# A change to a kernel

A Trainium2 kernel in Tile. Each change is traced through the code before it is run; then its result is given, and at the end why.

## The inputs

From the reference program:

~~~python
D_MODEL = 1024
BATCH = 1
SEQ = 2048
DEPTH = 1
DEC_BATCH = 8
DEC_SEQ = 16
PAST_LEN = 2048
CHUNK = 64
A_HEADS = 4
A_DK = 128
A_DV = 128
A_WIDTH = A_HEADS * A_DV
CONV_W = 4
B_HEADS = 8
B_DH = 64
B_WIDTH = B_HEADS * B_DH
BAND_CHUNKS = 8
BAND_PAST = BAND_CHUNKS * CHUNK
REL_MAX = 4 * CHUNK
REL_SIZE = REL_MAX + CHUNK
MIX_WIDTH = A_WIDTH + B_WIDTH
D_FF = 4 * D_MODEL
EPS = 1e-6
QA = 0
KA = QA + A_HEADS * A_DK
VA = KA + A_HEADS * A_DK
GA = VA + A_WIDTH
BA = GA + A_WIDTH
AA = BA + A_HEADS
QB = AA + A_HEADS
KB = QB + B_WIDTH
VB = KB + B_WIDTH
IN_COLS = VB + B_WIDTH
CONV_CH = GA - QA
kernel_name = "hybrid_gdn_chunkband_stream_step"
_drawn_inputs = setup_inputs
def setup_inputs(seed: int = 0) -> dict:
    key = jax.random.key(seed)
    ks = jax.random.split(key, 24)
    f32 = jnp.float32
    def nrm(k, shape, s):
        return jax.random.normal(k, shape, f32) * s
    band_len = min(BAND_PAST, PAST_LEN)
    dt = jnp.exp(jax.random.uniform(ks[16], (DEPTH, A_HEADS), f32, math.log(1e-3), math.log(1e-1)))
    return {
        "x_prompt": nrm(ks[0], (BATCH, SEQ, D_MODEL), 1.0),
        "x_sample": nrm(ks[1], (DEC_BATCH, DEC_SEQ, D_MODEL), 1.0),
        "state_conv": nrm(ks[2], (DEPTH, DEC_BATCH, CONV_W - 1, CONV_CH), 1.0),
        "state_gdn": nrm(ks[3], (DEPTH, DEC_BATCH, A_HEADS, A_DK, A_DV), 0.5),
        "cache_k_band": nrm(ks[4], (DEPTH, DEC_BATCH, band_len, B_HEADS, B_DH), 1.0),
        "cache_v_band": nrm(ks[5], (DEPTH, DEC_BATCH, band_len, B_HEADS, B_DH), 1.0),
        "c_prompt": nrm(ks[6], (BATCH, D_MODEL), 1.0),
        "c_sample": nrm(ks[7], (DEC_BATCH, D_MODEL), 1.0),
        "w_mod": nrm(ks[8], (DEPTH, D_MODEL, 6 * D_MODEL), D_MODEL ** -0.5),
        "b_mod": nrm(ks[9], (DEPTH, 6 * D_MODEL), 0.01),
        "norm1_g": 1.0 + nrm(ks[10], (DEPTH, D_MODEL), 0.1),
        "norm2_g": 1.0 + nrm(ks[11], (DEPTH, D_MODEL), 0.1),
        "w_in": nrm(ks[12], (DEPTH, D_MODEL, IN_COLS), D_MODEL ** -0.5),
        "conv_w": nrm(ks[13], (DEPTH, CONV_W, CONV_CH), CONV_W ** -0.5),
        "a_log": jnp.log(jax.random.uniform(ks[14], (DEPTH, A_HEADS), f32, 1.0, 16.0)),
        "dt_bias": dt + jnp.log(-jnp.expm1(-dt)),
        "gdn_norm_g": 1.0 + nrm(ks[15], (DEPTH, A_DV), 0.1),
        "qn_g": 1.0 + nrm(ks[17], (DEPTH, B_DH), 0.1),
        "kn_g": 1.0 + nrm(ks[18], (DEPTH, B_DH), 0.1),
        "rel_bias": nrm(ks[19], (DEPTH, B_HEADS, REL_SIZE), 0.5),
        "w_out": nrm(ks[20], (DEPTH, MIX_WIDTH, D_MODEL), MIX_WIDTH ** -0.5),
        "w_up": nrm(ks[21], (DEPTH, D_MODEL, D_FF), D_MODEL ** -0.5),
        "w_down": nrm(ks[22], (DEPTH, D_FF, D_MODEL), D_FF ** -0.5),
    }
def setup_inputs(seed=0):
    import zlib
    import numpy as np
    out = dict(_drawn_inputs(seed))
    spreads = {}
    factors = {'b_mod': 2.961, 'qn_g': 8.0, 'rel_bias': 3.622}
    for name, (base, spread) in spreads.items():
        noise = np.random.default_rng([zlib.crc32(name.encode()), seed]).standard_normal(out[name].shape)
        drawn = base * np.exp(spread * noise) if base else spread * noise
        out[name] = __import__('jax').numpy.asarray(drawn.astype(out[name].dtype))
    for name, factor in factors.items():
        out[name] = (out[name] * factor).astype(out[name].dtype)
    return out
~~~

## The kernel

This version passes the check below. Parts that the changes do not touch are left out, as marked.

~~~python
from contextlib import ExitStack
import concourse.bass as bass
import concourse.tile as tile
from concourse import mybir
from concourse.masks import make_identity
from concourse._compat import with_exitstack
F32 = mybir.dt.float32
F32R = mybir.dt.float32r
AF = mybir.ActivationFunctionType
ALU = mybir.AluOpType
AX = mybir.AxisListType.X
P = 128
D = 1024
KT = 8
SEQ = 2048
NTILE = 16
SMP = 16
NB = 8
SL = 16
AH = 4
BH = 8
DH = 64
FF = 4096
QB0 = 2056
GA0 = 1536
REL = 320
EXT = 768
# ... lines 28 to 39 stand in the diff
    return bass.AP(tensor=ap.tensor, offset=ap.offset, ap=dims)
def dram_ap(ap, offset, dims):
    return bass.AP(tensor=ap.tensor, offset=ap.offset + offset, ap=[list(d) for d in dims])
class Trunk:
    def __init__(self, ctx, tc, ins, outs):
        self.ctx, self.tc, self.nc = ctx, tc, tc.nc
        self.i, self.o = ins, outs
        nc = self.nc
        self.const = ctx.enter_context(tc.tile_pool(name="const", bufs=1))
        self.wp = ctx.enter_context(tc.tile_pool(name="wp", bufs=1))
        self.small = ctx.enter_context(tc.tile_pool(name="small", bufs=1))
        self.gp = ctx.enter_context(tc.tile_pool(name="psg", bufs=GP, space=bass.MemoryType.PSUM))
        d = lambda name, shape, dt=F32: nc.dram_tensor(name, shape, dt).ap()
        self.s_gate = d("s_gate", (2, 1 + NB, D))
        self.s_ext = d("s_ext", (BH, EXT))
        self.s_oa = d("s_oa", (NTILE + 1, P, 4, P))
        self.s_ob = d("s_ob", (NTILE + 1, P, 4, P))
        self.s_A = d("s_A", (len(BLOCKS1), 4, AH, 4, 32, 32))
        self.s_U = d("s_U", (len(BLOCKS1), 4, AH, 4, 32, 32))
        self.s_kt, self.s_vt, self.s_sg = (d(n, (NTILE + 1, P, AH * P)) for n in ("s_kt", "s_vt", "s_sg"))
        self.s_bias = d("s_bias", (BH, P, 640))
        self.s_bs = d("s_bs", (BH, SL, 528))
        self.s_kv = d("s_kv", (BH, P, NTILE, 2, P))
        self.s_q = d("s_q", (NTILE + 1, P, BH * DH))
        self.s_kn = d("s_kn", (P, BH * DH))
# ... lines 65 to 68 left out
    def tt(self, out, in0, in1, op, eng=None):
        (eng or self.nc.vector).tensor_tensor(out, in0, in1, op)
    def ts(self, out, in0, s1, op0, s2=None, op1=None, eng=None):
        e = eng or self.nc.vector
        if s2 is None:
            e.tensor_scalar(out, in0, s1, None, op0)
        else:
            e.tensor_scalar(out, in0, s1, s2, op0, op1)
    def act(self, out, in_, func, **kw):
        self.nc.scalar.activation(out, in_, func, **kw)
# ... lines 79 to 86 left out
    def split(self, hi, lo, src, lo_eng=None):
        self.nc.scalar.copy(hi, src)
        self.tt(lo, src, hi.bitcast(F32), ALU.subtract, eng=lo_eng)
    def later(self, fn, lag=1):
        self.deferred.append([lag, fn])
    def queue(self, gen, steps, key=None, lane=0):
        self.lanes[lane].append((key, gen))
# ... lines 94 to 97 left out
    def lane_step(self, lane):
        q = self.lanes[lane]
        while q:
# ... lines 101 to 103 left out
            q.pop(0)
        self.pending[lane] = 0
    def fill_step(self):
        for lane in (2, 1, 0):
            self.lane_step(lane)
    def drain_to(self, key):
        while any(k == key for q in self.lanes for k, _ in q):
            self.fill_step()
    def drain(self):
        while any(self.lanes):
            self.fill_step()
    def tick(self, cost=0):
        if any(self.lanes):
            self.fill_acc += cost * self.fill_rate
            while self.fill_acc >= 1.0:
                self.fill_acc -= 1.0
                self.fill_step()
# ... lines 121 to 129 left out
    def mm3(self, out, lh, ll, rh, rl, first, last):
        mm = self.nc.tensor.matmul
        mm(out, lh, rh, start=first, stop=False)
# ... lines 133 to 159 left out
    def constants(self):
        nc, c = self.nc, self.const
        self.ident = c.tile([P, P], F32, name="ident")
        make_identity(nc, self.ident)
        self.identr = c.tile([P, P], F32R, name="identr")
        nc.scalar.copy(self.identr, self.ident)
        self.sel = c.tile([P, 1 + NB], F32, name="sel")
        self.tt(self.sel, self.ident[:, 0:1 + NB], self.ident[:, 32:33 + NB], ALU.add)
        for g in (64, 96):
            self.tt(self.sel, self.sel, self.ident[:, g:g + 1 + NB], ALU.add)
# ... lines 170 to 174 left out
    def norm_rstd(self, ss, n, scale, name):
        t = self.small.tile([P, n], F32, tag="rstd", name=name, bufs=4)
        self.ts(t, ss, scale, ALU.mult, EPS, ALU.add)
        self.powr(t, t, -0.5)
        return t
    def modulation_start(self, first, tiles, p0):
        nc, i = self.nc, self.i
        R = 1 + NB
        self.modT = self.const.tile([P, 4, KT, R], F32, name="modT")
        self.cT = self.p1.tile([P, KT, 32], F32, name="cT")
# ... lines 185 to 194 stand in the diff
                nc.sync.dma_start(gains[8:16], i["norm2_g"][0].rearrange("(a b) -> a b", b=P))
                rows = p0.tile([P, 2, D], F32, name="rows")
                nc.gpsimd.memset(rows, 0.0)
                for k, sec in enumerate(dict.fromkeys(c[0] for c in first)):
                    nc.sync.dma_start(rows[0:R, k], dram_ap(i["b_mod"], sec * D, [[0, R], [1, D]]))
        th = p0.tile([P, D], F32, name="cth")[0:R]
        self.act(th, crow, AF.Tanh, scale=0.5)
        self.ts(crow, crow, 0.5, ALU.mult)
        self.stt(crow, th, 1.0, crow, ALU.add, ALU.mult)
        pt = self.pa.tile([P, 512], F32, tag="pa", name="pt")
        for k in range(KT):
            nc.tensor.transpose(pt[:, k * R:(k + 1) * R], crow[:, k * P:(k + 1) * P], self.ident[0:R, 0:R])
        nc.vector.memset(self.cT, 0.0)
        nc.vector.tensor_copy(self.cT[:, :, 0:R], pt[:, 0:KT * R].rearrange("p (k r) -> p k r", r=R))
        self.rowT = self.const.tile([P, 16], F32, name="rowT")
        pr = self.pa.tile([P, 512], F32, tag="pa", name="ptr")
# ... lines 211 to 232 stand in the diff
            rv = self.mod_load(*c, self.hp.tile([P, D], F32, tag="x", name="rawx", bufs=self.nx))
            self.later(lambda: self.mod_chunk(*c, rv), 2)
    def mod_load(self, sec, q, u, raw):
        c0 = sec * D + q * 256
        rv = raw.rearrange("p (a b) -> p a b", a=4)
        self.nc.sync.dma_start(rv, self.i["w_mod"][0][u * 512:(u + 1) * 512, c0:c0 + 256].rearrange("(k p) c -> p k c", p=P))
        return rv
    def mod_mm(self, ps, rv, u, first, last):
        for j in range(4):
            self.nc.tensor.matmul(ps[32 * j:32 * j + 32], self.cT[:, 4 * u + j], rv[:, j], start=first, stop=last)
    def mod_chunk(self, sec, q, u, rv):
        nc, i = self.nc, self.i
        R = 1 + NB
        if u == 0:
            self.mrow = self.cp.tile([P, 256], F32, tag="mrow", name="mrow", bufs=1)
            nc.gpsimd.memset(self.mrow, 0.0)
            nc.sync.dma_start(self.mrow[0:R], dram_ap(i["b_mod"], sec * D + q * 256, [[0, R], [1, 256]]))
        row = self.mrow
        ps = self.pa.tile([P, 512], F32, tag="pa", name="mps")[:, 0:256]
        self.mod_mm(ps, rv, u, True, True)
        self.tt(row, row, ps, ALU.add)
        if u:
            self.mod_finish(sec, q, row, self.pa, "pa")
    def mod_finish(self, sec, q, row, pool, tag):
        nc = self.nc
        R = 1 + NB
        kind, idx = (("sh", 0), ("sc", 1), ("g", 0), ("sh", 2), ("sc", 3), ("g", 1))[sec]
        pt = pool.tile([P, 512], F32, tag=tag, name="ptm")
        if kind == "g":
            nc.tensor.matmul(pt[0:R, 0:256], self.sel, row, start=True, stop=True)
            nc.vector.tensor_copy(row[0:R], pt[0:R, 0:256])
            nc.sync.dma_start(self.s_gate[idx, :, q * 256:(q + 1) * 256], row[0:R])
            return
        for j in range(2):
            nc.tensor.matmul(pt[:, j * R:(j + 1) * R], row[:, j * P:(j + 1) * P], self.sel, start=True, stop=True)
        pv = pt[:, 0:2 * R].rearrange("p (k r) -> p k r", r=R)
        m = self.modT[:, idx, 2 * q:2 * q + 2]
        if kind == "sc":
            g0 = (0 if idx == 1 else 8) + 2 * q
            self.stt(m, pv, 1.0, bcast(self.rowT[:, g0:g0 + 2], 2, R), ALU.add, ALU.mult)
        else:
            nc.vector.tensor_copy(m, pv)
    def x_src(self, t):
# ... lines 276 to 313 stand in the diff
            x = self.hp.tile([P, D], F32, tag="x", name="x", bufs=self.nx)
            nc.sync.dma_start(x, self.x_src(t))
        mv = self.small.tile([P, 2], F32, tag="bmv", name="bmv", bufs=2)
        if st is None:
            st = self.small.tile([P, 2, 6], F32, tag="bst", name="bst", bufs=NT2)
            for u in range(2):
                nc.vector.bn_stats(st[:, u], x[:, u * 512:(u + 1) * 512])
        nc.vector.bn_aggr(mv, st)
        ss = self.small.tile([P, 1], F32, tag="ss", name="ss", bufs=4)
        self.stt(ss, mv[:, 0:1], mv[:, 0:1], mv[:, 1:2], ALU.mult, ALU.add)
        r = self.norm_rstd(ss, 1, 1.0, "r")
        if self.inplace:
            self.act(x, x, AF.Copy, scale=r)
            return x
        xn = self.xnp.tile([P, D], F32, tag=self.xntag, name="xn", bufs=self.nxn)
        self.ts(xn, x, r, ALU.mult)
        return xn
    def phase1_consts(self):
# ... lines 332 to 338 left out
        def blockdiag(t):
            v = t.rearrange("p (b s) -> p b s", s=SL)
            sel(v, [[-SL, NB], [0, SL]], 0, 1)
            sel(v, [[SL, NB], [0, SL]], SL - 1, -1)
# ... lines 343 to 357 left out
        sel(bm, [[-SL, NB]], 0, 1)
        sel(bm, [[SL, NB]], SL - 1, -1)
        self.bm8 = bm
        self.gdng = c.tile([P, 1], F32, name="gdng")
        nc.sync.dma_start(self.gdng, dram_ap(i["gdn_norm_g"], 0, [[1, P], [1, 1]]))
        self.ts(self.gdng, self.gdng, 0.5, ALU.mult)
        self.qkg = c.tile([P, 2, DH], F32, name="qkg")
        nc.sync.dma_start(self.qkg[:, 0], dram_ap(i["qn_g"], 0, [[0, P], [1, DH]]))
        nc.sync.dma_start(self.qkg[:, 1], dram_ap(i["kn_g"], 0, [[0, P], [1, DH]]))
        self.ts(self.qkg[:, 0], self.qkg[:, 0], DH ** -0.5, ALU.mult)
        self.alog = c.tile([P, AH], F32, name="alog")
        self.dtb = c.tile([P, AH], F32, name="dtb")
        nc.sync.dma_start(self.alog, dram_ap(i["a_log"], 0, [[0, P], [1, AH]]))
# ... lines 371 to 394 stand in the diff
            w = self.cw[:, c, j:j + 1]
            if j == 0:
                self.act(y, src, AF.Copy, scale=w)
            else:
                self.stt(y, src, w, y, ALU.mult, ALU.add)
    def proj_a(self, tiles, hT, nxt=()):
        nc = self.nc
        n = len(tiles)
        T = n * P
        smp = SMP in tiles
# ... lines 405 to 410 left out
        def gates(half):
            xs = [] if half else [self.normed(None, t) for t in nxt]
            m = 256 + 8 * half
            ws = self.wslices("w_in", 0, GA0 + 256 * half, m, KT, 4)
            for j, tl in enumerate(tiles):
                tmps = self.load_a(nxt[j], xs[j], 0, 1) if j < len(xs) else None
                ps = self.gp.tile([P, 512], F32, tag="g", name="psg")
                for k in range(KT):
                    wh, wl = ws[k]
                    self.mm3(ps[:, 0:m], hT[:, k, 0, j * P:(j + 1) * P], hT[:, k, 1, j * P:(j + 1) * P], wh, wl,
# ... lines 421 to 423 left out
                self.act(th, ps[:, 0:256], AF.Tanh, scale=0.5)
# ... lines 425 to 429 left out
                if tmps:
                    self.load_b(j, tmps)
            for j in range(len(tiles), len(xs)):
                self.load_b(j, self.load_a(nxt[j], xs[j], 0, 1))
        gates(1)
        for h in range(AH):
            kq = self.bp.tile([P, 2, self.nt * P], F32, tag="kq", name="kq", bufs=8)
            blk["kq"].append(kq)
            for sec in (1, 0, 2):
                c = sec * 4 + h
                ws = self.wslices("w_in", 0, c * P, P, KT, KT)
                ps = self.gp.tile([P, 512], F32, tag="g", name="psq")
                pc = ps[:, 4:4 + T]
                for k in range(KT):
                    wh, wl = ws[k]
                    mm = nc.tensor.matmul
                    mm(pc, wh, hT[:, k, 0, 0:T], start=(k == 0), stop=False)
                    mm(pc, wh, hT[:, k, 1, 0:T], start=False, stop=False)
                    mm(pc, wl, hT[:, k, 0, 0:T], start=False, stop=(k == KT - 1))
                self.tick(24 * T)
                dst = kq[:, 1 - sec] if sec < 2 else self.cp.tile([P, self.nt * P], F32, tag="vT", name="vT", bufs=2)
# ... lines 451 to 455 left out
                if smp:
                    pres = self.cp.tile([P, NB, 3 + SL], F32, tag="pres", name="pres", bufs=2)
                    hs = self.hists[:, c].rearrange("p (b w) -> p b w", w=3)
                    pv = pc[:, Tp:T].rearrange("p (b s) -> p b s", s=SL)
                    nc.scalar.copy(pres[:, :, 0:3], hs)
                    nc.scalar.copy(pres[:, :, 3:], pv)
                    nc.scalar.copy(hs, pv[:, :, SL - 3:])
                    self.conv(y[:, Tp:T].rearrange("p (b s) -> p b s", s=SL), pres, c, P, sub=True)
# ... lines 464 to 472 left out
    def qkv_out(self, c, dst, tiles, ssq, ssk):
        nc = self.nc
        n, T, sec, h = len(tiles), len(tiles) * P, c // 4, c % 4
        pt = self.pa.tile([P, 512], F32, tag="pa", name="ptq")
        for j in range(n):
            nc.tensor.transpose(pt[:, j * P:(j + 1) * P], dst[:, j * P:(j + 1) * P], self.ident)
        if sec:
            st = self.cp.tile([P, self.nt * P], F32, tag="kvw", name="kvw", bufs=2)
            nc.scalar.copy(st[:, 0:T], pt[:, 0:T])
            dram = self.s_kt if sec == 1 else self.s_vt
            for j, tl in enumerate(tiles):
                nc.sync.dma_start(dram[tl][:, h * P:(h + 1) * P], st[:, j * P:(j + 1) * P])
        if sec == 2:
# ... lines 486 to 488 left out
        nc.vector.tensor_reduce((ssk if sec else ssq)[:, 0:n, h:h + 1],
# ... lines 490 to 493 left out
        S = [P, self.nt, AH]
# ... lines 495 to 511 left out
        self.act(u, u, AF.Exp, scale=-1.0)
# ... lines 513 to 531 left out
            ps = self.ps.tile([P, 512], F32, tag="ps", name="psd")
# ... lines 533 to 543 left out
    def tmp(self, tag, bufs=1):
        return self.tp.tile([P, 512], F32, tag=tag, name=tag, bufs=bufs)
    def psum(self, name):
        return self.ps.tile([P, 512], F32, tag="ps", name=name)
# ... lines 548 to 626 left out
        self.tt(g4(Ds), g4(E), bcast(strict, 1, AH), ALU.mult, eng=self.nc.gpsimd)
        self.tt(g4(E), g4(E), bcast(incl, 1, AH), ALU.mult)
        return E, Ds
    def gdn_pair(self, blk, j, E, Ds, bi):
        nc, g4 = self.nc, self.g4
        cs = slice(j * P, (j + 1) * P)
        A = g4(self.tmp("A", self.nA))
        for hp in range(2):
# ... lines 635 to 639 left out
            pv = pk.rearrange("p (u a i) -> p u a i", u=2, a=2)
# ... lines 641 to 648 left out
    def solve32(self, n, bi):
        nc = self.nc
        nb = 16 * n
        Z = self.hp.tile([P, D], F32, tag="big", name="Z", bufs=2).rearrange("p (j i) -> p j i", i=32)
# ... lines 653 to 657 left out
        T = self.tmp("Ds").rearrange("p (m i) -> p m i", m=16)
# ... lines 659 to 675 left out
    def gdn_inverse(self, tiles, A):
# ... lines 677 to 679 left out
        big = self.hp.tile([P, D], F32, tag="big", name="TW", bufs=2).rearrange("p (j h i) -> p j h i", j=4, h=AH)
        TW = {j: big[:, n] for n, j in enumerate(js)}
# ... lines 682 to 711 left out
    def gdn_c1(self, blk, j, X):
        g4, mm = self.g4, self.nc.tensor.matmul
        cs = slice(j * P, (j + 1) * P)
# ... lines 715 to 727 left out
        py = self.psum("pY")
# ... lines 729 to 770 left out
        self.act(oT, pt, AF.Copy, scale=self.gdng)
        nc.sync.dma_start(self.s_oa[tl], g4(oT))
    def gdn_sample(self, blk, j, U, ld, qk, prev):
# ... lines 774 to 776 left out
        cs = slice(j * P, (j + 1) * P)
# ... lines 778 to 783 left out
        for h in range(AH + 1):
# ... lines 785 to 790 left out
            if h < AH:
                nsb = self.sample_state(h + 1) if h + 1 < AH else None
                ps = self.psum("psS")
                pv = ps[:, 0:256].rearrange("p (b a s) -> p b a s", a=2, s=SL)
# ... lines 795 to 806 left out
        ps = self.psum("psg8")
# ... lines 808 to 812 left out
        for h in range(AH + 1):
# ... lines 814 to 820 left out
            if h < AH:
                wm = self.big()
                self.tt(wm, bcast(w2[:, h * P:(h + 1) * P], 1, NB), bcast(self.bm8, 2, P), ALU.mult)
                sb = self.sample_state(h)
                self.tt(sb, sb, bcast(eg[:, :, h], 2, P), ALU.mult, eng=nc.gpsimd)
# ... lines 826 to 828 left out
    def big(self):
        return self.hp.tile([P, D], F32, tag="big", name="big", bufs=2).rearrange("p (b v) -> p b v", v=P)
    def sample_state(self, h):
        sb = self.big()
        self.nc.sync.dma_start(sb, self.i["state_gdn"][0, :, h].rearrange("b k v -> k b v"))
        return sb
    def proj_b(self, tiles, hT, nxt=()):
        xs = []
        for sec in (1, 0, 2):
            if sec == 2:
                xs = [self.normed(None, t) for t in nxt]
            for half in range(2):
                ws = self.wslices("w_in", 0, QB0 + sec * 512 + half * 256, 256, KT, 4)
                last = sec == 2 and half
                for j, tl in enumerate(tiles):
                    tmps = self.load_a(nxt[j], xs[j], 0, 1) if last and j < len(nxt) else None
                    self.proj_b_tile(sec, half, tl, hT, j, ws)
                    if tmps:
                        self.load_b(j, tmps)
        for j in range(len(tiles), len(nxt)):
            self.load_b(j, self.load_a(nxt[j], xs[j], 0, 1))
        self.flush()
    def proj_b_tile(self, sec, half, tl, hT, j, ws):
        nc = self.nc
        H = BH // 2
        cs = slice(half * 256, (half + 1) * 256)
        hs = slice(half * H, (half + 1) * H)
        ps = self.gp.tile([P, 512], F32, tag="g", name="psb")[:, 0:256]
        for k in range(KT):
            wh, wl = ws[k]
            self.mm3(ps, hT[:, k, 0, j * P:(j + 1) * P], hT[:, k, 1, j * P:(j + 1) * P], wh, wl, k == 0, k == KT - 1)
        self.tick(24 * 256)
        raw = self.qp.tile([P, 256], F32, tag="qraw", name="qraw", bufs=3)
        rv = raw.rearrange("p (h d) -> p h d", d=DH)
        nc.scalar.copy(raw, ps)
        if sec < 2:
            sq = self.qp.tile([P, 256], F32, tag="sqb", name="sqb", bufs=1)
# ... lines 866 to 868 left out
            self.ts(ss, ss, 1.0 / DH, ALU.mult, EPS, ALU.add)
            self.powr(ss, ss, -0.5)
            self.tt(rv, rv, bcast(ss, 2, DH), ALU.mult)
            self.tt(rv, rv, bcast(self.qkg[:, sec], 1, H), ALU.mult)
        if sec == 0:
            nc.sync.dma_start(self.s_q[tl][:, cs], raw)
            return
        nm = "k" if sec == 1 else "v"
        if tl == SMP:
            nc.sync.dma_start(self.o[nm + "new_sample"][0].rearrange("b s h d -> (b s) (h d)")[:, cs], raw)
            if sec == 1:
                nc.sync.dma_start(self.s_kn[:, cs], raw)
            return
        if tl >= 12:
            nc.sync.dma_start(
                self.o[nm + "band_prompt"][0, 0, (tl - 12) * P:(tl - 11) * P].rearrange("s h d -> s (h d)")[:, cs], raw)
        st = self.qp.tile([P, H, 2, DH], F32R, tag="stk", name="stk", bufs=3)
        self.split(st[:, :, 0], st[:, :, 1], rv)
        if sec == 2:
# ... lines 888 to 890 left out
    def k_out(self, st, hs, tl):
        nc = self.nc
        H = BH // 2
        kT = self.qp.tile([P, H, P], F32R, tag="kTs", name="kTs", bufs=1)
        pt = self.pa.tile([P, 512], F32, tag=self.patag, name="ptk")
# ... lines 896 to 899 left out
    def conv_gen(self):
        nc = self.nc
        for src, w, dst in ((self.hist, 3, self.o["conv_prompt"][0].rearrange("b w c -> (b w) c")),
                            (self.hists, 24, self.o["conv_sample"][0].rearrange("b w c -> (b w) c"))):
            for g in range(3):
                ps = self.ps.tile([P, 512], F32, tag="ps", name="pcs")
                for u in range(4):
                    nc.tensor.transpose(ps[0:w, u * P:(u + 1) * P], src[:, g * 4 + u], self.ident)
# ... lines 908 to 911 left out
    def phase1(self):
        nc, tc = self.nc, self.tc
        with ExitStack() as st:
            P_ = lambda name, **kw: st.enter_context(tc.tile_pool(name=name, bufs=1, **kw))
            right = ExitStack()
            R_ = lambda name, bufs=1, **kw: right.enter_context(tc.tile_pool(name=name, bufs=bufs, side="right", **kw))
            self.p1, self.hp, self.qp = (P_(x) for x in ("p1c", "p1h", "p1q"))
            self.bp = R_("p1b")
            self.ps = R_("p1ps", 3, space=bass.MemoryType.PSUM)
            pst = ExitStack()
            self.pa = pst.enter_context(tc.tile_pool(name="p1pa", bufs=5 - GP, side="right", space=bass.MemoryType.PSUM))
            self.patag = "pa"
            self.nt = max(len(b) for b in BLOCKS1)
# ... lines 925 to 936 stand in the diff
            B = BLOCKS1
# ... lines 938 to 944 stand in the diff
                if bi == 1:
                    self.rel_bias()
                self.drain_to(bi - 2)
                blk = self.proj_a(tiles, self.hT, B[bi + 1] if bi in LATE else ())
                if bi == last:
                    break
                self.gdn(blk, tiles, bi)
                self.pace(0.95 * (cb(bi) * (bi not in LATE) + ca(bi + 1)), 6000)
                if bi not in LATE:
                    self.proj_b(tiles, self.hT, B[bi + 1])
            pst.close()
            self.pa = R_("p1pa2", 1, space=bass.MemoryType.PSUM)
            self.ap2 = R_("p1att", 1, space=bass.MemoryType.PSUM)
            self.ap = R_("p1at")
            self.queue(self.attention_first(BLOCKS2[0]), 1 + BH + BH // 2 * len(BLOCKS2[0]) + BH + 2, lane=2)
# ... lines 960 to 963 left out
            for b, nb in zip(rest, rest[1:] + [None]):
                self.proj_b(B[b], self.hT, B[nb] if nb is not None else ())
# ... lines 966 to 968 left out
        self.pa, self.patag = self.gp, "g"
        self.ap = self.ctx.enter_context(tc.tile_pool(name="p2a", bufs=1, side="right"))
        self.ap2 = self.ctx.enter_context(tc.tile_pool(name="p2att", bufs=1, space=bass.MemoryType.PSUM, side="right"))
    def rel_bias(self):
        nc = self.nc
        x = self.hp.tile([P, D], F32, tag="big", name="ext", bufs=2)
        ext, rev = x[0:BH, 0:REL], x[32:32 + BH, 0:EXT]
        nc.sync.dma_start(ext, self.i["rel_bias"][0])
        nc.vector.memset(rev[:, EXT - 64:], 0.0)
# ... lines 978 to 985 stand in the diff
        return s
    def softmax_to(self, s, ps, bias):
        nc = self.nc
        sv = s if len(ps.shape) == 2 else s.rearrange("p (z c) -> p z c", z=2)
        sm = self.small.tile([P, 4], F32, tag="sm", name="sm", bufs=4)
        nc.vector.tensor_tensor_reduce(sv, ps, bias, 1.0, NEG, ALU.add, ALU.max, sm[:, 0:1])
        self.ts(sm[:, 1:2], sm[:, 0:1], -1.0, ALU.mult)
        self.act(s, s, AF.Exp, bias=sm[:, 1:2], accum_out=sm[:, 2:3])
        nc.vector.reciprocal(sm[:, 3:4], sm[:, 2:3])
        self.ts(s, s, sm[:, 3:4], ALU.mult)
    def attention(self, tiles):
        m = len([t for t in tiles if t != SMP])
        return self.attention_gen(tiles), (BH + 1) * m + 4
    def attention_first(self, tiles):
# ... lines 1000 to 1003 left out
        W = n * P
# ... lines 1005 to 1008 left out
        def load(h):
            KV = ap.tile([P, n, 2, P], F32R, tag="KV", name="KV", bufs=2)
            bias = ap.tile([P, W], F32, tag="bias", name="bias", bufs=2)
            nc.gpsimd.dma_start(KV, self.s_kv[h, :, 0:n])
            nc.sync.dma_start(bias, self.s_bias[h, :, 640 - W:])
            nc.gpsimd.memset(bias[0:64, W - 64:], NEG)
            heads[h] = KV, bias
        def load_q(hp, j):
            q = ap.tile([P, 2, DH], F32, tag="q", name="q", bufs=2)
            nc.sync.dma_start(q, self.s_q[tiles[j]][:, hp * P:(hp + 1) * P].rearrange("p (h d) -> p h d", d=DH))
            qs = ap.tile([P, 2, 2, 2, DH], F32R, tag="qs", name="qs", bufs=1)
            self.split(qs[:, 0], qs[:, 1], bcast(q, 2, 2))
# ... lines 1021 to 1027 left out
            Q[hp, j] = Qt
        def scores(h):
            KV, bias = heads[h]
            ps = psum("psS")
            s = ap.tile([P, nk * P], F32, tag="S", name="sS", bufs=2)
# ... lines 1033 to 1035 left out
            for j in range(n):
                cs = slice(offs[j] * P, offs[j + 1] * P)
                self.softmax_to(s[:, cs], ps[:, cs], bias[:, W - (j + 1) * P:])
            return s
        def probs(h, s):
            pp = psum("psP")
            for a in range(nk):
                nc.tensor.transpose(pp[:, a * P:(a + 1) * P], s[:, a * P:(a + 1) * P], self.ident)
            PT = ap.tile([P, nk, 2, P], F32R, tag="PT", name="PT", bufs=1)
            self.split(PT[:, :, 0], PT[:, :, 1], pp[:, 0:nk * P].rearrange("p (a t) -> p a t", t=P))
            return PT
        def values(h, PT):
            KV = heads[h][0]
            pv = psum("pv").rearrange("p (z j t) -> p j z t", z=2, j=2)
            for j in range(n):
                for a in range(j + 1):
                    mm(pv[:, j], KV[:, a, 1], PT[:, offs[j] + a], start=(a == 0), stop=(a == j))
            pv = pv.rearrange("p j z t -> p z j t")
            tm = ap.tile([64, 2, n, P], F32, tag="otmp", name="otmp", bufs=1)
            nc.scalar.copy(tm, pv[64:128])
            self.tt(tm, tm, pv[0:64], ALU.add)
# ... lines 1057 to 1061 left out
        load(0)
        yield
        pr, PT = {}, {}
        for h in range(BH + 2):
            if h >= 2:
                values(h - 2, PT.pop(h - 2))
            if 1 <= h <= BH:
                PT[h - 1] = probs(h - 1, pr.pop(h - 1))
                yield
            if h < BH:
# ... lines 1072 to 1075 left out
                if h + 1 < BH:
                    load(h + 1)
                pr[h] = scores(h)
            yield
    def attention_gen(self, tiles):
        nc = self.nc
        mm = nc.tensor.matmul
        tiles = [t for t in tiles if t != SMP]
        n = len(tiles)
        k0 = max(0, tiles[0] - 4)
        W = tiles[-1] + 1 - k0
        ap, ap2 = self.ap, self.ap2
        heads, Q = {}, {}
        def psum(name):
            if name in ("pv", "pq"):
                return ap2.tile([P, 512], F32, tag="pv", name=name, bufs=4 - GP)
            return ap2.tile([P, 1024], F32, tag="att", name=name, bufs=2)
        def load_k(h):
            if h < BH:
                KV = ap.tile([P, 2080], F32R, tag="KV", name="KV", bufs=2)[:, 0:W * 2 * P].rearrange("p (t a c) -> p t a c", a=2, c=P)
                bias = ap.tile([P, 640], F32, tag="bias", name="bias", bufs=2)
                nc.gpsimd.dma_start(KV, self.s_kv[h, :, k0:k0 + W])
                nc.sync.dma_start(bias, self.s_bias[h])
                nc.gpsimd.memset(bias[0:64, 576:640], NEG)
                nc.gpsimd.memset(bias[64:P, 0:64], NEG)
                heads[h] = KV, bias
        def load_q(hp, t):
            q = ap.tile([P, 2, DH], F32, tag="q", name="q", bufs=2)
            nc.sync.dma_start(q, self.s_q[t][:, hp * P:(hp + 1) * P].rearrange("p (h d) -> p h d", d=DH))
            qs = ap.tile([P, 2, 2, 2, DH], F32R, tag="qs", name="qs", bufs=1)
            self.split(qs[:, 0], qs[:, 1], bcast(q, 2, 2))
            return qs
        def prep_q(hp, t, qs):
# ... lines 1109 to 1115 left out
            Q[hp, t] = Qt
# ... lines 1117 to 1119 left out
        def scores(h, t):
            m, w0 = span(t)
            KV, bias = heads[h]
# ... lines 1123 to 1129 left out
            return self.softmax(ap, ps[:, c0:c0 + m * P], bias[:, (5 - m) * P:640], m * P)
        def probs(h, t, pr):
            m, w0 = span(t)
            pp = psum("psP")
            for a in range(m):
                nc.tensor.transpose(pp[:, a * P:(a + 1) * P], pr[:, a * P:(a + 1) * P], self.ident)
            PT = ap.tile([P, 5, 2, P], F32R, tag="PT", name="PT", bufs=2)
            self.split(PT[:, 0:m, 0], PT[:, 0:m, 1], pp[:, 0:m * P].rearrange("p (a t) -> p a t", t=P))
            return PT
        def values(h, t, PT):
            m, w0 = span(t)
            KV = heads[h][0]
            pv = psum("pv")
            for a in range(m):
                mm(pv[:, 0:256].rearrange("p (z t) -> p z t", z=2), KV[:, w0 + a, 1], PT[:, a], start=(a == 0), stop=(a == m - 1))
            tm = ap.tile([64, 256], F32, tag="otmp", name="otmp", bufs=2)
            nc.scalar.copy(tm, pv[64:128, 0:256])
            self.tt(tm, tm, pv[0:64, 0:256], ALU.add)
            o = ap.tile([64, P], F32, tag="of", name="of", bufs=2)
# ... lines 1149 to 1153 left out
        todo = [(hp, t) for hp in range(4) for t in tiles]
        def next_q():
            hp, t = todo.pop(0)
            return hp, t, load_q(hp, t)
# ... lines 1158 to 1163 left out
        units = [(h, t) for h in range(BH) for t in tiles]
        pr, PT = {}, {}
        for i in range(len(units) + 3):
            if i >= 3:
                h, t = units[i - 3]
                values(h, t, PT.pop(i - 3))
                if t == tiles[-1]:
                    load_k(h + 2)
            if 2 <= i < len(units) + 2:
                PT[i - 2] = probs(*units[i - 2], pr.pop(i - 2))
# ... lines 1174 to 1179 left out
            yield
    def sample_gen(self):
        nc, i = self.nc, self.i
        mm = nc.tensor.matmul
        gt = lambda nm: self.fp.tile([P, D], F32, tag="gate", name=nm, bufs=2).rearrange("p (a q t) -> p a q t", a=2, q=4)
        qk, qb = gt("qk"), gt("qb")
        QT, KnT = qk[:, 0], qk[:, 1]
        bias = self.ap.tile([P, 640], F32, tag="bias", name="bias_s", bufs=2)[:, 0:528]
# ... lines 1188 to 1194 stand in the diff
        hm = self.sp.tile([P, BH], F32, name="hm", bufs=1)
        nc.gpsimd.memset(hm, 1.0)
        for base, cm, st in ((0, 1, -SL), (SL - 1, -1, SL)):
            nc.gpsimd.affine_select(hm, hm, pattern=[[st, BH]], compare_op=ALU.is_ge, fill=0.0, base=base, channel_multiplier=cm)
        hu = self.sp.tile([P, 2], F32, name="hu", bufs=1)
        nc.vector.tensor_reduce(hu.unsqueeze(2), hm.rearrange("p (a u) -> p u a", u=2), AX, ALU.add)
        yield
        for nat, dst in zip(nats, (QT, KnT)):
            pt = self.gp.tile([P, 512], F32, tag="g", name="psn")
            for p in range(4):
                nc.tensor.transpose(pt[:, p * P:(p + 1) * P], nat[:, p * P:(p + 1) * P], self.ident)
            nc.scalar.copy(dst, pt.rearrange("p (a t) -> p a t", t=P))
        oT = self.sp.tile([P, 4, P], F32, name="oTs", bufs=1)
        yield
        for b in range(NB):
# ... lines 1210 to 1213 left out
            for t in range(4):
                if t == 2:
                    yield
                kn = self.sp.tile([P, 4, P], F32, tag="kn", name="kn", bufs=2)
                nc.sync.dma_start(kn, i["cache_k_band"][0, b, t * P:(t + 1) * P].rearrange("p (a u) d -> p a (u d)", u=2))
                kns.append(kn)
                if t % 2:
                    yield
                    pt = self.ap2.tile([P, 1024], F32, tag="att", name="psk", bufs=2)
                    for w in range(2):
                        for p in range(4):
                            nc.tensor.transpose(pt[:, (4 * w + p) * P:(4 * w + p + 1) * P], kns[t - 1 + w][:, p], self.ident)
                    pv = pt.rearrange("p (w a t) -> p w a t", w=2, a=4)
                    for a in range(2):
                        nc.scalar.copy(KTs[a][:, :, (t - 1) * P:(t + 1) * P].rearrange("p a (w t) -> p w a t", w=2),
                                       pv[:, :, 2 * a:2 * a + 2])
            for a in range(2):
                nc.sync.dma_start(vns[a], i["cache_v_band"][0, b, a * 256:(a + 1) * 256].rearrange("(t p) h d -> p t (h d)", p=P))
                nc.vector.tensor_copy(KTs[a][:, :, 512:528], KnT[:, 2 * a:2 * a + 2, b * SL:(b + 1) * SL])
            vw = self.hp.tile([P, 4, P], F32, tag="htmp", name="vw", bufs=2).rearrange("p a b -> p (a b)")[0:SL]
            nc.sync.dma_start(vw, self.o["vnew_sample"][0, b].rearrange("s h d -> s (h d)"))
            Q = qb[:, b % 2].rearrange("p a t -> p (a t)")
            for u in range(2):
                q0 = Q[u * 64:(u + 1) * 64, 0:1]
                dst = bass.AP(tensor=q0.tensor, offset=q0.offset + u * SL, ap=[list(q0.ap[0]), [2 * SL, 4], [1, SL]])
                nc.vector.tensor_copy(dst, QT[u * 64:(u + 1) * 64, :, b * SL:(b + 1) * SL])
            yield
            ps = self.ap2.tile([P, 1024], F32, tag="att", name="psSs", bufs=2).rearrange("p (z c) -> p z c", z=2)[:, :, 0:264]
            for z in range(2):
                for p in range(4):
                    rs = slice(2 * SL * p, 2 * SL * (p + 1))
                    mm(ps[rs, z], Q[:, rs], KTs[p // 2][:, p % 2, z * 264:(z + 1) * 264], start=True, stop=True)
            pr = self.softmax(self.ap, ps, bias.rearrange("p (z c) -> p z c", z=2), 528)
            yield
            pp = self.ap2.tile([P, 1024], F32, tag="att", name="psPs", bufs=2)
            for t in range(4):
                nc.tensor.transpose(pp[:, t * P:(t + 1) * P], pr[:, t * P:(t + 1) * P], self.ident)
            nc.tensor.transpose(pp[0:SL, 512:640], pr[:, 512:528], self.ident)
            PT = self.ap.tile([P, 5, 2, P], F32R, tag="PT", name="PTs", bufs=2).bitcast(F32).rearrange("p a b t -> p (a b t)")
            nc.scalar.copy(PT[:, 0:512], pp[:, 0:512])
            nc.vector.tensor_copy(PT[0:SL, 512:640], pp[0:SL, 512:640])
            yield
            po = self.ap2.tile([P, 512], F32, tag="pv", name="psos", bufs=4 - GP)
            for t in range(5):
                for p in range(4):
                    rs, cs = slice(2 * SL * p, 2 * SL * (p + 1)), slice(p * P, (p + 1) * P)
                    pt = PT[:, t * P + rs.start:t * P + rs.stop] if t < 4 else PT[0:SL, 512 + rs.start:512 + rs.stop]
                    mm(po[rs, 0:P], pt, vns[t // 2][:, t % 2, cs] if t < 4 else vw[:, cs], start=(t == 0), stop=(t == 4))
            on = self.ap.tile([P, DH], F32, tag="on", name="on", bufs=1)
            self.ts(on, po[:, DH:P], hu[:, 1:2], ALU.mult)
            self.stt(on, po[:, 0:DH], hu[:, 0:1], on, ALU.mult, ALU.add)
            yield
            pt = self.ap2.tile([P, 512], F32, tag="pv", name="psot", bufs=4 - GP)[0:64, 0:P]
            nc.tensor.transpose(pt, on, self.ident)
            pov = pt.rearrange("p (a u s) -> p a u s", u=2, s=SL)
            for u in range(2):
                nc.vector.tensor_copy(oT[u * 64:(u + 1) * 64, :, b * SL:(b + 1) * SL], pov[:, :, u])
            yield
        nc.sync.dma_start(self.s_ob[SMP], oT)
    def gate_tile(self, idx, smp):
        nc = self.nc
        g = self.fp.tile([P, D], F32, tag="gate", name="gate", bufs=2)
        if smp:
            nc.sync.dma_start(g, dram_ap(self.s_gate, (idx * (1 + NB) + 1) * D, [[D, NB], [0, SL], [1, D]]))
        else:
            nc.sync.dma_start(g, dram_ap(self.s_gate, idx * (1 + NB) * D, [[0, P], [1, D]]))
        return g
    def out_proj(self, tiles, gates):
        nc = self.nc
        x1 = []
        for j, t in enumerate(tiles):
            cs = slice(j * P, (j + 1) * P)
            for q, src in enumerate((self.s_oa, self.s_ob)):
                f = self.hp.tile([P, 4, P], F32, tag="htmp", name="of", bufs=2)
                nc.sync.dma_start(f, src[t])
                ks = slice(4 * q, 4 * q + 4)
                self.split(self.hT[:, ks, 0, cs], self.hT[:, ks, 1, cs], f)
        sts = [self.small.tile([P, 2, 6], F32, tag="bst", name="ost", bufs=NT2) for _ in tiles]
        for group in ((0,), (1,), (2, 3)):
            wq = [self.wslices("w_out", 0, q * 256, 256, KT, 4) for q in group]
            for j, t in enumerate(tiles):
                if group[0] == 0:
                    x = self.fp.tile([P, D], F32, tag="x1", name="x1", bufs=self.nt)
                    nc.sync.dma_start(x, self.x_src(t))
                    x1.append(x)
                cs = slice(j * P, (j + 1) * P)
# ... lines 1300 to 1309 left out
                if group[-1] == 3:
                    xn = self.normed(x1[j], t, sts[j])
# ... lines 1312 to 1321 left out
        ps = self.gp.tile([P, 512], F32, tag="g", name="psu")
# ... lines 1323 to 1338 left out
    def ffn(self, tiles, h2, x1):
        nc = self.nc
        n = len(tiles)
        T = n * P
# ... lines 1343 to 1373 left out
    def phase2(self):
        nc, tc = self.nc, self.tc
        with ExitStack() as st:
# ... lines 1377 to 1380 left out
            self.hT = self.p2.tile([P, KT, 2, self.nt * P], F32R, name="hT2")
# ... lines 1382 to 1429 left out
~~~

## The check

Each version is built for the chip and then run in the instruction-level simulator with its race detector on. The run must end, and the outputs must be finite and agree with the reference within bounds. A version can fail by a data race, a semaphore race, a deadlock, NaN or inf, wrong values, a read of memory that it has not written, or a refusal by the build. The simulator fills memory that was never written with NaN and refuses most reads of bytes that still belong to an earlier tile. Tile gives a tile its slot at its first write; tiles of one tag take their slots in the order in which the code first writes them, while other ready work may be reordered; a deadlock over slots is found when the kernel is built. The race detector takes semaphore waits and drains, with what follows from them, as order. Queue order serves between TensorE's matmuls and transposes, except in the row-tile case below; on another engine it does not order a compute instruction's write after an earlier compute instruction's read, whatever the distance. It also counts as data races, when nothing orders them, two engines on one PSUM bank and 32-partition quadrant, reads included; two matmuls from different row tiles of one tiling mode into one bank and quadrant; and two Pool instructions in which different Q7 cores both read or both write the same 16 partitions, the cores being counted from each operand's start partition. A wait on an engine's compute instruction covers its earlier compute instructions. Most reads of SBUF or PSUM bytes last written under another tensor's name are refused, padding included.

## Change 1, to the kernel above

~~~diff
--- before.py
+++ after.py
@@ -28,12 +28,12 @@
 EPS = 1e-6
 NEG = -1.0e30
 BLOCKS1 = [[0, 1, SMP], [2, 3, 4], [5, 6, 7], [8, 9, 10], [11, 12, 13], [14, 15]]
-BLOCKS2 = [[0, 1], [2, 3, 4, 5], [6, 7, 8, 9], [10, 11, 12, 13], [14, 15, SMP]]
+BLOCKS2 = [[0, 1], [2, 3, 4], [5, 6, 7, 8], [9, 10, 11, 12], [13, 14, 15, SMP]]
 NGRP = 4
 NT2 = max(len(b) for b in BLOCKS2)
 LATE = (4, 2)
 GP = 3
-NPRE = 9
+NPRE = 12
 def bcast(ap, axis, n):
     dims = [list(x) for x in ap.ap]
     dims.insert(axis, [0, n])
@@ -185,10 +185,16 @@
         crow = p0.tile([P, D], F32, name="crow")[0:R]
         nc.sync.dma_start(crow[0:1], i["c_prompt"])
         nc.sync.dma_start(crow[1:R], i["c_sample"])
-        load = lambda n: self.mod_load(*first[n], p0.tile([P, D], F32, tag="raw0", name="raw0", bufs=NPRE))
         rvs, xs = [], []
-        for n in range(min(NPRE, len(first))):
-            rvs.append(load(n))
+        def load(n):
+            pool, tag, bufs = (self.hp, "big", 2) if n in (NPRE, NPRE + 1) else (p0, "raw0", NPRE)
+            rvs.append(self.mod_load(*first[n], pool.tile([P, D], F32, tag=tag, name="raw0", bufs=bufs)))
+        for n in range(min(NPRE + 2, len(first))):
+            load(n)
+            if n % 4 == 3 and len(xs) < len(tiles):
+                x = self.hp.tile([P, D], F32, tag="x", name="x", bufs=self.nx)
+                nc.sync.dma_start(x, self.x_src(tiles[len(xs)]))
+                xs.append(x)
             if n == 1:
                 gains = p0.tile([16, P], F32, name="gains")
                 nc.sync.dma_start(gains[0:8], i["norm1_g"][0].rearrange("(a b) -> a b", b=P))
@@ -211,22 +217,27 @@
         nc.tensor.transpose(pr[:, 0:16], gains, self.ident[0:16, 0:16])
         nc.vector.tensor_copy(self.rowT, pr[:, 0:16])
         order = list(dict.fromkeys(c[0] for c in first))
+        xs = [self.normed(x, t) for x, t in zip(xs, tiles)]
+        done = []
+        def finish():
+            sec, q, row = done.pop(0)
+            self.mod_finish(sec, q, row, self.gp, "g")
+            if sec == first[-1][0] and q % 2:
+                for j, t in enumerate(tiles):
+                    self.load_bq(j, q // 2, self.load_aq(t, xs[j], 0, 1, q // 2))
         for n, (sec, q, u) in enumerate(first):
-            if n + NPRE < len(first):
-                rvs.append(load(n + NPRE))
-            if n % 4 == 3 and len(xs) < len(tiles):
-                x = self.hp.tile([P, D], F32, tag="x", name="x", bufs=self.nx)
-                nc.sync.dma_start(x, self.x_src(tiles[len(xs)]))
-                xs.append(x)
             if u == 0:
                 ps = self.gp.tile([P, 512], F32, tag="g", name="mps")[:, 0:256]
             self.mod_mm(ps, rvs[n], u, u == 0, u == 1)
+            if n + NPRE + 2 < len(first):
+                load(n + NPRE + 2)
             if u:
                 row = rows[:, order.index(sec), q * 256:(q + 1) * 256]
                 self.tt(row, row, ps, ALU.add)
-                self.mod_finish(sec, q, row, self.gp, "g")
-        self.conv_consts(p0)
-        return xs
+                done.append((sec, q, row))
+                if len(done) > 1:
+                    finish()
+        finish()
     def mod_step(self):
         if self.mod_todo:
             c = self.mod_todo.pop(0)
@@ -276,38 +287,33 @@
         if t == SMP:
             return self.i["x_sample"].rearrange("b s d -> (b s) d")
         return self.i["x_prompt"][0, t * P:(t + 1) * P, :]
-    def load_hT(self, tiles, xs, sh, sc):
-        for j, t in enumerate(tiles):
-            xn = self.normed(xs[j] if xs else None, t)
-            self.load_b(j, self.load_a(t, xn, sh, sc))
-            self.fill_step()
     def load_a(self, t, xn, sh, sc):
-        nc = self.nc
-        tmps = []
-        for q in range(2):
-            ks = slice(4 * q, 4 * q + 4)
-            ps = self.pa.tile([P, 512], F32, tag=self.patag, name="psh").rearrange("p (k t) -> p k t", t=P)
+        return [self.load_aq(t, xn, sh, sc, q) for q in range(2)]
+    def load_aq(self, t, xn, sh, sc, q):
+        nc = self.nc
+        ks = slice(4 * q, 4 * q + 4)
+        ps = self.pa.tile([P, 512], F32, tag=self.patag, name="psh").rearrange("p (k t) -> p k t", t=P)
+        for k in range(4):
+            nc.tensor.transpose(ps[:, k], xn[:, (4 * q + k) * P:(4 * q + k + 1) * P], self.ident)
+        tmp = self.hp.tile([P, 4, P], F32, tag="htmp", name="htmp", bufs=2)
+        if t == SMP:
+            f = lambda a: a.rearrange("p k (b s) -> p k b s", s=SL)
+            self.tt(f(tmp), f(ps), bcast(self.modT[:, sc, ks, 1:], 3, SL), ALU.mult)
+            self.tt(f(tmp), f(tmp), bcast(self.modT[:, sh, ks, 1:], 3, SL), ALU.add)
+        else:
             for k in range(4):
-                nc.tensor.transpose(ps[:, k], xn[:, (4 * q + k) * P:(4 * q + k + 1) * P], self.ident)
-            tmp = self.hp.tile([P, 4, P], F32, tag="htmp", name="htmp", bufs=2)
-            tmps.append(tmp)
-            if t == SMP:
-                f = lambda a: a.rearrange("p k (b s) -> p k b s", s=SL)
-                self.tt(f(tmp), f(ps), bcast(self.modT[:, sc, ks, 1:], 3, SL), ALU.mult)
-                self.tt(f(tmp), f(tmp), bcast(self.modT[:, sh, ks, 1:], 3, SL), ALU.add)
-            else:
-                for k in range(4):
-                    a, b = self.modT[:, sc, 4 * q + k, 0:1], self.modT[:, sh, 4 * q + k, 0:1]
-                    if k % 2:
-                        self.act(tmp[:, k], ps[:, k], AF.Identity, scale=a, bias=b)
-                    else:
-                        self.ts(tmp[:, k], ps[:, k], a, ALU.mult, b, ALU.add)
-        return tmps
+                a, b = self.modT[:, sc, 4 * q + k, 0:1], self.modT[:, sh, 4 * q + k, 0:1]
+                if k % 2:
+                    self.act(tmp[:, k], ps[:, k], AF.Identity, scale=a, bias=b)
+                else:
+                    self.ts(tmp[:, k], ps[:, k], a, ALU.mult, b, ALU.add)
+        return tmp
     def load_b(self, j, tmps):
-        cs = slice(j * P, (j + 1) * P)
         for q, tmp in enumerate(tmps):
-            ks = slice(4 * q, 4 * q + 4)
-            self.split(self.hT[:, ks, 0, cs], self.hT[:, ks, 1, cs], tmp)
+            self.load_bq(j, q, tmp)
+    def load_bq(self, j, q, tmp):
+        cs, ks = slice(j * P, (j + 1) * P), slice(4 * q, 4 * q + 4)
+        self.split(self.hT[:, ks, 0, cs], self.hT[:, ks, 1, cs], tmp)
     def normed(self, x, t, st=None):
         nc = self.nc
         if x is None:
@@ -371,24 +377,23 @@
         nc.sync.dma_start(self.dtb, dram_ap(i["dt_bias"], 0, [[0, P], [1, AH]]))
         self.act(self.alog, self.alog, AF.Exp)
         self.ts(self.alog, self.alog, -1.0, ALU.mult)
-    def conv_consts(self, p0):
+    def conv_consts(self):
         nc, c, i = self.nc, self.p1, self.i
         self.cw = c.tile([P, 12, 4], F32, name="cw")
         self.hist = c.tile([P, 12, 3], F32, name="hist")
         nc.vector.memset(self.hist, 0.0)
         self.hists = c.tile([P, 12, NB * 3], F32, name="hists")
-        for g in range(3):
-            gs = slice(g * 512, (g + 1) * 512)
-            t = p0.tile([24, D], F32, tag="cwt", name="cwt", bufs=3)
-            w4, h24 = t[0:4, 0:512], t[0:24, 512:1024]
-            nc.sync.dma_start(w4, i["conv_w"][0][:, gs])
-            nc.sync.dma_start(h24, i["state_conv"][0].rearrange("b w c -> (b w) c")[:, gs])
+        for g in range(6):
+            gs = slice(g * 256, (g + 1) * 256)
+            t = self.qp.tile([P, 256], F32, tag="qraw", name="cwt", bufs=3)
+            nc.sync.dma_start(t[0:24], i["state_conv"][0].rearrange("b w c -> (b w) c")[:, gs])
+            nc.sync.dma_start(t[24:28], i["conv_w"][0][:, gs])
             ps = self.pa.tile([P, 512], F32, tag="pa", name="psc")
-            for k in range(4):
-                nc.tensor.transpose(ps[:, k * 4:(k + 1) * 4], w4[:, k * P:(k + 1) * P], self.ident[0:4, 0:4])
-                nc.tensor.transpose(ps[:, 64 + k * 24:64 + (k + 1) * 24], h24[:, k * P:(k + 1) * P], self.ident[0:24, 0:24])
-            self.ts(self.cw[:, 4 * g:4 * g + 4], ps[:, 0:16].rearrange("p (k r) -> p k r", r=4), 0.5, ALU.mult)
-            nc.vector.tensor_copy(self.hists[:, 4 * g:4 * g + 4], ps[:, 64:160].rearrange("p (k r) -> p k r", r=24))
+            for k in range(2):
+                nc.tensor.transpose(ps[:, k * 28:(k + 1) * 28], t[0:28, k * P:(k + 1) * P], self.ident[0:28, 0:28])
+            pv = ps[:, 0:56].rearrange("p (k r) -> p k r", r=28)
+            self.ts(self.cw[:, 2 * g:2 * g + 2], pv[:, :, 24:28], 0.5, ALU.mult)
+            nc.vector.tensor_copy(self.hists[:, 2 * g:2 * g + 2], pv[:, :, 0:24])
     def conv(self, y, pre, c, n, sub=None):
         for j in range(4):
             src = pre[:, j:j + n] if sub is None else pre[:, :, j:j + SL]
@@ -925,12 +930,13 @@
             self.nx, self.nA, self.inplace = 3, 4, True
             self.hT = self.p1.tile([P, KT, 2, self.nt * P], F32R, name="hT1")
             with tc.tile_pool(name="p0", bufs=1, side="right") as p0:
-                xs = self.modulation_start([(sec, q, u) for q in range(4) for sec in (1, 0) for u in range(2)],
-                                           BLOCKS1[0], p0)
+                self.modulation_start([(sec, q, u) for q in range(4) for sec in (1, 0) for u in range(2)],
+                                      BLOCKS1[0], p0)
             self.mod_todo = [(sec, q, u) for sec in (2, 3, 4, 5) for q in range(4) for u in range(2)]
             self.tp = R_("p1t")
             self.cp = pst.enter_context(tc.tile_pool(name="p1a", bufs=1, side="right"))
             self.phase1_consts()
+            self.conv_consts()
             S0 = self.tp.tile([P, AH, P], F32, tag="S", name="S", bufs=1)
             nc.vector.memset(S0, 0.0)
             self.S = S0
@@ -938,7 +944,6 @@
             ca = lambda b: 24 * (512 + 1536) * len(B[b])
             cb = lambda b: 24 * 1536 * len(B[b])
             last = len(B) - 1
-            self.load_hT(B[0], xs, 0, 1)
             for bi, tiles in enumerate(B):
                 self.bi = bi
                 self.keep["w_in"] = bi == 0
@@ -978,8 +983,8 @@
         nc.vector.tensor_copy(rev[:, EXT - 64 - REL:EXT - 64], ext[:, ::-1])
         nc.vector.tensor_copy(rev[:, 0:EXT - 64 - REL], bcast(ext[:, REL - 1], 1, EXT - 64 - REL))
         nc.sync.dma_start(self.s_ext, rev)
-        nc.sync.dma_start(self.s_bias, dram_ap(self.s_ext, P, [[EXT, BH], [-1, P], [1, 640]]))
-        nc.sync.dma_start(self.s_bs, dram_ap(self.s_ext, P, [[EXT, BH], [-1, SL], [1, 528]]))
+        nc.gpsimd.dma_start(self.s_bias, dram_ap(self.s_ext, P, [[EXT, BH], [-1, P], [1, 640]]))
+        nc.gpsimd.dma_start(self.s_bs, dram_ap(self.s_ext, P, [[EXT, BH], [-1, SL], [1, 528]]))
     def softmax(self, ap, ps, bias, n):
         s = ap.tile([P, 640], F32, tag="S", name="sS", bufs=3)[:, 0:n]
         self.softmax_to(s, ps, bias)
@@ -1188,7 +1193,7 @@
         nc.sync.dma_start(bias, self.s_bs.rearrange("h s c -> (h s) c"))
         nats = []
         for src in (self.s_q[SMP], self.s_kn):
-            nat = self.sp.tile([P, 512], F32, tag="kn", name="nat", bufs=2)
+            nat = self.hp.tile([P, 4, P], F32, tag="htmp", name="nat", bufs=2).rearrange("p a b -> p (a b)")
             nc.sync.dma_start(nat, src)
             nats.append(nat)
         nc.vector.memset(qb, 0.0)
~~~

### Trace

1. The hunks, in order.
- `BLOCKS2` regrouped; `NT2` stays 4. `NPRE` 9 to 12: `raw0` slots in `p0`.
- Load loop: up to 14 loads, two on tag `big` of `hp`; `x` loads move here.
- Compute loop: `normed` moves up, `mod_finish` lags by one group, `load_aq`/`load_bq` run inside `finish` (tags `g`, `pa`, `htmp`, `hT`).
- `load_hT` removed; `load_a`, `load_b` split by `q`.
- `conv_consts`: tag `qraw` of `qp`, six groups, one 28-row transpose.
- `phase1`: call sites.
- `rel_bias`: two DRAM-to-DRAM DMAs move to `nc.gpsimd`.
- `sample_gen`: `nat` moves to tag `htmp`.

2. `BLOCKS2`. The first block is still `[0, 1]`. For `[13, 14, 15, SMP]`: `k0 = 9`, `W = 7`, 1792 columns. For `[5..8]`: `k0 = 1`, `W = 8`, 2048 of 2080 columns. For `[2, 3, 4]`: `k0 = 0`, `W = 5`. All fit `KV`. How `phase2` paces the blocks is left out.

3. Load loop. `len(first)` is 4·2·2 = 16, so n runs 0..13. Loads 0..11 take the twelve `raw0` slots; 12 and 13 take the two `big` slots, shape `[P, D]` as in other `big` tiles. `x` loads at n = 3, 7, 11 give three tiles for `nx = 3`. Does a later load wait in a cycle? Load 14 is written at compute trip n = 0 (0+14 < 16), after `mod_mm` reads `rvs[0]`; load 15 at n = 1, after `rvs[1]` is read. Each reuses a slot whose readers come earlier. `rvs[14]` and `rvs[15]` are appended before trips 14 and 15. The `big` tiles are released after trips 12 and 13, before `rel_bias`.

4. Space. `p0` gains three `raw0` slots, 3·4096 = 12288 bytes per partition, and loses three `cwt` slots, 3·4096 = 12288 bytes. Net change is zero. `cwt` at `[P, 256]` equals `qraw`, and `nat` at `[P, 4, P]` equals `htmp`; no tag grows.

5. Order of `finish`. Groups arrive as (sec, q) = (1,0), (0,0), (1,1), (0,1), … (0,3) at n = 1, 3, … 15. `finish` at n = 3 pops (1,0), at n = 5 (0,0), at n = 7 (1,1), at n = 9 (0,1). `first[-1][0]` is 0, so (0,1) triggers `load_aq(..., q=0)`, reading `modT[:, 1, 0:4]` and `modT[:, 0, 0:4]`. `mod_finish` writes `modT[:, idx, 2q:2q+2]`; q = 0, 1 of both sections are written by then. At n = 15 (1,3) pops, and the last `finish()` pops (0,3), which triggers half 1 with `ks = 4:8` complete. Both halves of `hT` are written for j = 0, 1, 2. `rowT` is written ahead of the loop. Eight groups, eight finishes.

6. Tag `g`, three slots. Written order: mps0, mps1, ptm0, mps2, ptm1, …; each `mps` is released by `self.tt(row, row, ps, ...)`, which precedes the next `finish`; each `ptm` by its own `stt` or copy. No tile waits on a later one. Each `mps` group (u = 0, 1) has no other matmul between its halves, since `finish` runs only after u = 1.

7. Names needed earlier. `load_aq` uses `self.patag`, `self.hT`, `self.hp`; `normed` uses `self.nx`, `self.inplace`; all are set above the `with tc.tile_pool(name="p0"...)` line. `powr` is left out. If it used a tile made in `phase1_consts`, the earlier `normed` would fail in Python. `constants` has lines 170 to 174 left out, so this cannot be settled from the print. The removed `self.fill_step()` served lanes with no printed `queue` call before it. The in-place `self.act(x, x, AF.Copy, scale=r)` and the alternating ScalarE and VectorE reads of `psh` act on tiles whose dependencies and bank sharing Tile serializes. `htmp` (2 slots) and `pa` (2 slots) are each consumed by the `split` before the next tile.

8. `conv_consts`. 6·256 = 1536 columns. Rows 0..23 come from `state_conv`, rows 24..27 from `conv_w`; the transpose reads `t[0:28]`, all written, from partition 0. The DMA to partition 24 is no engine operand. Outputs fill `ps[:, 0:28]` and `ps[:, 28:56]`, fp32, aligned; `pv` reads exactly those. Channel group `2g+k` holds columns `g*256 + k*128`, that is `c*128`: g = 0 gives 0, 1; g = 5 gives 10, 11. Columns 24:28 go to `cw` with factor 0.5, columns 0:24 to `hists`. Row count 28 is a single row tile from partition 0. The mapping matches the readers in `conv` and `proj_a`.

9. `rel_bias` on the Pool queue. The source pattern `[[EXT, BH], [-1, P], [1, 640]]` from offset 128 spans 1..767 within each row, in bounds. It makes 8·128 = 1024 runs of 2560 bytes; `s_bs` makes 128 runs. Does that overflow the descriptor ring? The Trainium skill, "Debugging Trainium Hangs", warns that too many descriptors for the 16 KiB-per-partition carveout hang a Pool-queue DMA. With 16-byte descriptors, 1024 per side is 16 KiB, spread over a ring of 16 partitions with 16 KiB each: one sixteenth. Queue placement gives no order between the write of `s_ext` and these reads; the Trainium skill, "DMA: Bandwidth & Descriptors", requires a wait on the first DMA's semaphore. That wait comes from Tile's tracking of `s_ext`, needed equally when both DMAs stood on `nc.sync`. No cast and no transpose is involved.

10. `nat` on `htmp`. Both slots are taken by the two `nats`, then a `yield` comes, then the transposes release them. Can another `htmp` tile be first written inside that gap, with the transposes queued behind its reader? `out_proj` writes `of` tiles on `htmp`; such a DMA would wait for the release of `nat` 0, whose transposes are written later. Those transposes need only `nat`, `ident` and a `g` slot. Their evacuation `nc.scalar.copy(dst, ...)` shares ScalarE with `split`, but ready work may be reordered past a tile waiting for a slot. A cycle needs only one `g` tile first written before `psn` by a matmul that depends on `of`; that depends on where `phase2` steps the generator, which is left out. `vw` too is kept across four yields, but on one slot only. Conversely, a `nat` load waits only for earlier `htmp` tiles, whose readers precede it. `self.hp` is live in `sample_gen`, as `vw` uses it. The printed lines form no cycle.

11. Weighing. No printed line gives a certain fault. Two doubts rest on unseen lines: a slot deadlock on `htmp` in step 10, and `powr` in step 7; the deadlock ranks first among them. The riskiest printed access is the early read of `modT` by `load_aq`, closed by `if sec == first[-1][0] and q % 2`, which fires only after both sections of that half are written. The version is expected to pass.

Verdict before the run: it passes the check (chance of passing: 72 in 100).

### Result

The version passed the check. It also gave the right result on a Trainium2 chip.

## Why change 1 passed

A near version failed with a data race:

~~~text
PsumBankConflict: PSUM bank conflict (core 0): PE WRITE(psc_445) and the earlier PE WRITE(psc_445) both use PSUM bank 3, partitions 0-31, and nothing orders them: the earlier instruction is PE instruction #135 and engine PE is only synchronized with PE instructions through #109. PSUM collision: two Tensor Engine matmuls from different row tiles (stationary operands at SBUF partitions 32 and 0, tiling mode 32x128) write the same PSUM bank quadrant (partitions 0-127 and 0-127) without ordering. The PE array runs different row tiles of one tiling mode concurrently; on trn2 this is NRT error 1004 (PSUM_COLLISION) at 4 or more fp32 columns per matmul and silently wrong sums at 1-2 columns.
[cut]
~~~

From that version to this one:

~~~diff
--- before.py
+++ after.py
@@ -387,13 +387,12 @@
             gs = slice(g * 256, (g + 1) * 256)
             t = self.qp.tile([P, 256], F32, tag="qraw", name="cwt", bufs=3)
-            w4, h24 = t[32:36], t[0:24]
-            nc.sync.dma_start(w4, i["conv_w"][0][:, gs])
-            nc.sync.dma_start(h24, i["state_conv"][0].rearrange("b w c -> (b w) c")[:, gs])
+            nc.sync.dma_start(t[0:24], i["state_conv"][0].rearrange("b w c -> (b w) c")[:, gs])
+            nc.sync.dma_start(t[24:28], i["conv_w"][0][:, gs])
             ps = self.pa.tile([P, 512], F32, tag="pa", name="psc")
             for k in range(2):
-                nc.tensor.transpose(ps[:, k * 4:(k + 1) * 4], w4[:, k * P:(k + 1) * P], self.ident[32:36, 32:36])
-                nc.tensor.transpose(ps[:, 64 + k * 24:64 + (k + 1) * 24], h24[:, k * P:(k + 1) * P], self.ident[0:24, 0:24])
-            self.ts(self.cw[:, 2 * g:2 * g + 2], ps[:, 0:8].rearrange("p (k r) -> p k r", r=4), 0.5, ALU.mult)
-            nc.vector.tensor_copy(self.hists[:, 2 * g:2 * g + 2], ps[:, 64:112].rearrange("p (k r) -> p k r", r=24))
+                nc.tensor.transpose(ps[:, k * 28:(k + 1) * 28], t[0:28, k * P:(k + 1) * P], self.ident[0:28, 0:28])
+            pv = ps[:, 0:56].rearrange("p (k r) -> p k r", r=28)
+            self.ts(self.cw[:, 2 * g:2 * g + 2], pv[:, :, 24:28], 0.5, ALU.mult)
+            nc.vector.tensor_copy(self.hists[:, 2 * g:2 * g + 2], pv[:, :, 0:24])
     def conv(self, y, pre, c, n, sub=None):
         for j in range(4):
~~~

The exposed place is `conv_consts`, where the 4 rows of `conv_w` and the 24 rows of `state_conv` now share one `qraw` tile and one PSUM tile `psc`. `nc.sync.dma_start(t[24:28], ...)` packs the weights directly under the history, so one transpose of `t[0:28, ...]` moves both. Both transposes of a group start at partition 0, one row tile, and queue order serves between them.

The near version set `w4, h24 = t[32:36], t[0:24]` and alternated transposes of the two into one `psc`. The message names two PE writes of `psc_445` in bank 3, with stationary operands at partitions 32 and 0. These match a `w4` and an `h24` transpose; `k` is not named. Their columns were disjoint, which does not help.

The rule comes from the message and the Trainium skill, "PSUM — Partial Sum Buffer", which agree: different row tiles of one tiling mode must not write one bank and quadrant unordered, with error 1004 from four fp32 columns up. The near version wrote 4 and 24 columns; no chip result for it is shown.

The kernel before the change also had two transposes per `k`, protected by `t[0:4, 0:512]` and `t[0:24, 512:1024]` both starting at partition 0.

The trace in hindsight. Step 8 decided it: "a single row tile from partition 0". Step 11 ranked the `modT` read riskiest, yet the near version broke in `conv_consts`.

Step 7 is false in "each consumed by the `split`": `split` reads `tmp`, not `psh`; `psh` on `pa` is read by the `tt`, `act` and `ts` in `load_aq`. Step 7 is also false in saying that `load_aq` uses `self.hT`: it is `load_bq` that writes it. Step 10 is false in "kept across four yields": three lie between the load of `vw` and the matmul that reads it.

Step 7 (`powr`) and step 10 (`phase2` pacing) rested on left-out lines; the build settles both, with no slot deadlock. Step 9 assumed that Tile tracks `s_ext` and estimated the ring; the race check and the chip run bear these out.

To carry over. When small operands are repacked into one SBUF tile for TensorE transposes that write one PSUM tile, check the start partition of each operand: starts in different row tiles of one tiling mode, such as 0 and 32, write the same bank and quadrant without order even at disjoint columns, unless a wait or a drain lies between them.
